# Final RMS norm and output tail redistributed over the engines, with the first PE work of layer 0 reordered

A Trainium2 kernel in raw Bass, reviewed for correctness before it was run.

## The reference

~~~python
import math
import jax, jax.numpy as jnp
from jax import lax
import numpy as np
D_MODEL = 1024
BATCH = 1
SEQ = 256
DEPTH = 2
HEAD_DIM = 64
ROPE_THETA = 10000.0
EPS = 1e-6
SWA_WIDTH = D_MODEL // 2
SWA_Q_HEADS = SWA_WIDTH // HEAD_DIM
SWA_KV_HEADS = SWA_Q_HEADS // 4
SWA_GROUP = SWA_Q_HEADS // SWA_KV_HEADS
WINDOW = 128
BLOCK = 128
DIFF_V_DIM = 2 * HEAD_DIM
DIFF_WIDTH = D_MODEL - SWA_WIDTH
DIFF_HEADS = DIFF_WIDTH // DIFF_V_DIM
MIX_WIDTH = SWA_WIDTH + DIFF_WIDTH
COL_QA = SWA_Q_HEADS * HEAD_DIM
COL_KA = SWA_KV_HEADS * HEAD_DIM
COL_VA = SWA_KV_HEADS * HEAD_DIM
COL_QD = DIFF_HEADS * 2 * HEAD_DIM
COL_KD = DIFF_HEADS * 2 * HEAD_DIM
COL_VD = DIFF_HEADS * DIFF_V_DIM
IN_COLS = COL_QA + COL_KA + COL_VA + COL_QD + COL_KD + COL_VD
SPLITS = [COL_QA, COL_QA + COL_KA, COL_QA + COL_KA + COL_VA,
          COL_QA + COL_KA + COL_VA + COL_QD,
          COL_QA + COL_KA + COL_VA + COL_QD + COL_KD]
D_FF = 3584
N_EXPERTS = 8
TOP_K = 2
MOE_ROWS = 256
N_DENSE = (DEPTH + 1) // 2
N_MOE = DEPTH // 2
N_MOD = 6
kernel_name = "hybrid_swa_sink_diffattn_moe_adaln_encoder"
def rms_norm(x, g):
    xf = x.astype(jnp.float32)
    y = xf * lax.rsqrt(jnp.mean(xf * xf, axis=-1, keepdims=True) + EPS)
    return (y * g.astype(jnp.float32)).astype(x.dtype)
def rope_tables(positions):
    inv = 1.0 / (ROPE_THETA ** (jnp.arange(0, HEAD_DIM, 2, dtype=jnp.float32) / HEAD_DIM))
    ang = positions.astype(jnp.float32)[..., None] * inv
    return jnp.cos(ang)[:, :, None, :], jnp.sin(ang)[:, :, None, :]
def apply_rope(t, cos, sin):
    t1, t2 = jnp.split(t.astype(jnp.float32), 2, axis=-1)
    return jnp.concatenate([t1 * cos - t2 * sin, t2 * cos + t1 * sin], axis=-1).astype(t.dtype)
def window_attention(q, k, v, sink):
    B, S = q.shape[0], q.shape[1]
    nb = S // BLOCK
    qb = q.reshape(B, nb, BLOCK, SWA_KV_HEADS, SWA_GROUP, HEAD_DIM)
    def band(t):
        tb = t.reshape(B, nb, BLOCK, SWA_KV_HEADS, HEAD_DIM)
        tp = jnp.pad(tb, ((0, 0), (1, 1), (0, 0), (0, 0), (0, 0)))
        return jnp.concatenate([tp[:, :-2], tp[:, 1:-1], tp[:, 2:]], axis=2)
    kb, vb = band(k), band(v)
    q_pos = jnp.arange(S).reshape(nb, BLOCK)
    k_pos = (jnp.arange(nb)[:, None] - 1) * BLOCK + jnp.arange(3 * BLOCK)[None, :]
    kp = k_pos[:, None, :]
    valid = (jnp.abs(q_pos[:, :, None] - kp) <= WINDOW) & (kp >= 0) & (kp < S)
    s = jnp.einsum('bnqhgd,bnkhd->bnhgqk', qb, kb,
                   preferred_element_type=jnp.float32) * (HEAD_DIM ** -0.5)
    s = jnp.where(valid[None, :, None, None], s, -jnp.inf)
    sk = sink.astype(jnp.float32).reshape(1, 1, SWA_KV_HEADS, SWA_GROUP, 1, 1)
    m = jnp.maximum(s.max(axis=-1, keepdims=True), sk)
    p = jnp.exp(s - m)
    p = p / (p.sum(axis=-1, keepdims=True) + jnp.exp(sk - m))
    o = jnp.einsum('bnhgqk,bnkhd->bnqhgd', p.astype(v.dtype), vb)
    return o.reshape(B, S, SWA_WIDTH)
def diff_attention(q, k, v, lam, subln_g, lambda_init):
    B, S = q.shape[0], q.shape[1]
    nb = S // BLOCK
    qb = jnp.moveaxis(q.reshape(B, nb, BLOCK, DIFF_HEADS, 2, HEAD_DIM), 1, 0)
    def one_block(q_blk):
        s = jnp.einsum('bqhcd,bkhcd->bhcqk', q_blk, k,
                       preferred_element_type=jnp.float32) * (HEAD_DIM ** -0.5)
        p = jax.nn.softmax(s, axis=-1)
        a = p[:, :, 0] - lam * p[:, :, 1]
        return jnp.einsum('bhqk,bkhe->bqhe', a.astype(v.dtype), v)
    o = lax.map(one_block, qb)
    o = jnp.moveaxis(o, 0, 1).reshape(B, S, DIFF_HEADS, DIFF_V_DIM)
    o = rms_norm(o, subln_g) * (1.0 - lambda_init)
    return o.reshape(B, S, DIFF_WIDTH)
def token_mixer(h, cos, sin, w_in, w_out, sink, lq1, lk1, lq2, lk2, subln_g, lambda_init):
    B, S = h.shape[0], h.shape[1]
    proj = h @ w_in
    qa, ka, va, qd, kd, vd = jnp.split(proj, SPLITS, axis=-1)
    qa = apply_rope(qa.reshape(B, S, SWA_Q_HEADS, HEAD_DIM), cos, sin)
    ka = apply_rope(ka.reshape(B, S, SWA_KV_HEADS, HEAD_DIM), cos, sin)
    va = va.reshape(B, S, SWA_KV_HEADS, HEAD_DIM)
    qd = apply_rope(qd.reshape(B, S, 2 * DIFF_HEADS, HEAD_DIM), cos, sin).reshape(B, S, DIFF_HEADS, 2, HEAD_DIM)
    kd = apply_rope(kd.reshape(B, S, 2 * DIFF_HEADS, HEAD_DIM), cos, sin).reshape(B, S, DIFF_HEADS, 2, HEAD_DIM)
    vd = vd.reshape(B, S, DIFF_HEADS, DIFF_V_DIM)
    lam = (jnp.exp(jnp.sum(lq1.astype(jnp.float32) * lk1.astype(jnp.float32)))
           - jnp.exp(jnp.sum(lq2.astype(jnp.float32) * lk2.astype(jnp.float32))) + lambda_init)
    ya = window_attention(qa, ka, va, sink)
    yd = diff_attention(qd, kd, vd, lam, subln_g, lambda_init)
    return jnp.concatenate([ya, yd], axis=-1) @ w_out
def swiglu(h, w_gate, w_up, w_down):
    return (jax.nn.silu(h @ w_gate) * (h @ w_up)) @ w_down
def moe_swiglu(h, router_w, w_gate, w_up, w_down):
    B, S, D = h.shape
    xt = h.reshape(-1, D)
    N = xt.shape[0]
    logits = jnp.dot(xt, router_w, preferred_element_type=jnp.float32)
    top_val, top_idx = lax.top_k(logits, TOP_K)
    top_w = jax.nn.softmax(top_val, axis=-1)
    flat_e = top_idx.reshape(-1)
    flat_tok = jnp.repeat(jnp.arange(N, dtype=jnp.int32), TOP_K)
    flat_w = top_w.reshape(-1)
    order = jnp.argsort(flat_e)
    sorted_e = flat_e[order]
    counts = jnp.bincount(flat_e, length=N_EXPERTS)
    starts = jnp.cumsum(counts) - counts
    padded = (counts + MOE_ROWS - 1) // MOE_ROWS * MOE_ROWS
    pad_ends = jnp.cumsum(padded)
    pad_starts = pad_ends - padded
    dest = pad_starts[sorted_e] + jnp.arange(N * TOP_K) - starts[sorted_e]
    P = (N * TOP_K + MOE_ROWS - 1) // MOE_ROWS * MOE_ROWS + N_EXPERTS * MOE_ROWS
    n_chunks = P // MOE_ROWS
    buf_tok = jnp.full((P,), N, jnp.int32).at[dest].set(flat_tok[order])
    buf_w = jnp.zeros((P,), jnp.float32).at[dest].set(flat_w[order])
    chunk_e = jnp.minimum(jnp.searchsorted(pad_ends, jnp.arange(n_chunks) * MOE_ROWS, side='right'),
                          N_EXPERTS - 1)
    xs = xt[jnp.minimum(buf_tok, N - 1)].reshape(n_chunks, MOE_ROWS, D)
    def expert_block(args):
        xc, e = args
        return swiglu(xc, w_gate[e], w_up[e], w_down[e])
    ys = lax.map(expert_block, (xs, chunk_e)).reshape(P, D)
    out = jnp.zeros((N, D), ys.dtype).at[buf_tok].add(ys * buf_w[:, None].astype(ys.dtype), mode='drop')
    return out.reshape(B, S, D)
def setup_inputs(seed: int = 0) -> dict:
    key = jax.random.key(seed)
    ks = jax.random.split(key, 24)
    f32 = jnp.float32
    nrm = lambda k, shape, s: jax.random.normal(k, shape, f32) * s
    D, F, E = D_MODEL, D_FF, N_EXPERTS
    return {
        "x": nrm(ks[0], (BATCH, SEQ, D), 1.0),
        "c": nrm(ks[1], (BATCH, D), 1.0),
        "positions": jnp.broadcast_to(jnp.arange(SEQ, dtype=jnp.int32)[None, :], (BATCH, SEQ)),
        "ada_w": nrm(ks[2], (DEPTH, D, N_MOD * D), D ** -0.5),
        "ada_b": nrm(ks[3], (DEPTH, N_MOD * D), 0.02),
        "norm_mix_g": 1.0 + nrm(ks[4], (DEPTH, D), 0.02),
        "norm_ffn_g": 1.0 + nrm(ks[5], (DEPTH, D), 0.02),
        "w_in": nrm(ks[6], (DEPTH, D, IN_COLS), D ** -0.5),
        "w_out": nrm(ks[7], (DEPTH, MIX_WIDTH, D), MIX_WIDTH ** -0.5),
        "sink": nrm(ks[8], (DEPTH, SWA_Q_HEADS), 0.5),
        "lam_q1": nrm(ks[9], (DEPTH, HEAD_DIM), 0.1),
        "lam_k1": nrm(ks[10], (DEPTH, HEAD_DIM), 0.1),
        "lam_q2": nrm(ks[11], (DEPTH, HEAD_DIM), 0.1),
        "lam_k2": nrm(ks[12], (DEPTH, HEAD_DIM), 0.1),
        "subln_g": 1.0 + nrm(ks[13], (DEPTH, DIFF_V_DIM), 0.02),
        "ffn_w_gate": nrm(ks[14], (N_DENSE, D, F), D ** -0.5),
        "ffn_w_up": nrm(ks[15], (N_DENSE, D, F), D ** -0.5),
        "ffn_w_down": nrm(ks[16], (N_DENSE, F, D), F ** -0.5),
        "router_w": nrm(ks[17], (N_MOE, D, E), D ** -0.5),
        "moe_w_gate": nrm(ks[18], (N_MOE, E, D, F), D ** -0.5),
        "moe_w_up": nrm(ks[19], (N_MOE, E, D, F), D ** -0.5),
        "moe_w_down": nrm(ks[20], (N_MOE, E, F, D), F ** -0.5),
        "final_g": 1.0 + nrm(ks[21], (D,), 0.02),
    }
def reference(x, c, positions, ada_w, ada_b, norm_mix_g, norm_ffn_g, w_in, w_out, sink,
              lam_q1, lam_k1, lam_q2, lam_k2, subln_g, ffn_w_gate, ffn_w_up, ffn_w_down,
              router_w, moe_w_gate, moe_w_up, moe_w_down, final_g):
    cos, sin = rope_tables(positions)
    c_act = jax.nn.silu(c)
    for layer in range(DEPTH):
        mod = c_act @ ada_w[layer] + ada_b[layer]
        sh_m, sc_m, g_m, sh_f, sc_f, g_f = [t[:, None, :] for t in jnp.split(mod, N_MOD, axis=-1)]
        lambda_init = 0.8 - 0.6 * math.exp(-0.3 * layer)
        h = rms_norm(x, norm_mix_g[layer]) * (1.0 + sc_m) + sh_m
        x = x + g_m * token_mixer(h, cos, sin, w_in[layer], w_out[layer], sink[layer],
                                  lam_q1[layer], lam_k1[layer], lam_q2[layer], lam_k2[layer],
                                  subln_g[layer], lambda_init)
        h = rms_norm(x, norm_ffn_g[layer]) * (1.0 + sc_f) + sh_f
        if layer % 2 == 0:
            i = layer // 2
            y = swiglu(h, ffn_w_gate[i], ffn_w_up[i], ffn_w_down[i])
        else:
            i = layer // 2
            y = moe_swiglu(h, router_w[i], moe_w_gate[i], moe_w_up[i], moe_w_down[i])
        x = x + g_f * y
    return rms_norm(x, final_g)
_drawn_inputs = setup_inputs
def setup_inputs(seed=0):
    import zlib
    import numpy as np
    out = dict(_drawn_inputs(seed))
    spreads = {}
    factors = {'norm_mix_g': 2.72,
     'sink': 64.0,
     'lam_q1': 4.274,
     'lam_q2': 2.974,
     'subln_g': 3.343,
     'final_g': 7.581}
    for name, (base, spread) in spreads.items():
        noise = np.random.default_rng([zlib.crc32(name.encode()), seed]).standard_normal(out[name].shape)
        drawn = base * np.exp(spread * noise) if base else spread * noise
        out[name] = __import__('jax').numpy.asarray(drawn.astype(out[name].dtype))
    for name, factor in factors.items():
        out[name] = (out[name] * factor).astype(out[name].dtype)
    return out
~~~

## The kernel before

This version passed the check below.

Parts that the change does not touch are left out, as marked.

~~~python
import collections
import math
from contextlib import ExitStack
import numpy as np
import concourse.bass as bass
from concourse import mybir
ALU = mybir.AluOpType
ACT = mybir.ActivationFunctionType
AX_X = mybir.AxisListType.X
F32 = mybir.dt.float32
F32R = mybir.dt.float32r
I32 = mybir.dt.int32
U32 = mybir.dt.uint32
P = 128
D = 1024
SEQ = 256
DEPTH = 2
NT = SEQ // P
KD = D // P
HEAD = 64
HALF = HEAD // 2
EPS = 1e-6
N_WIN = 8
N_DIFF = 4
WIN_WIDTH = 512
IN_COLS = 2304
D_FF = 3584
BLOCK = 512
NB = D_FF // BLOCK
HB = BLOCK // 2
N_EXP = 8
MAX_OVER = 5
SCALE = HEAD ** -0.5
MASKED = -1e30
ROUNDER = 12582912.0
TWO_PI_PARTS = (6.28125, 0.0019350051879882812, 3.0199159819567e-07)
CH = 4096
PART = CH // 2
PARTS = 6
IN_CHUNKS = 5
OUT_CHUNKS = 2
ADA_CHUNKS = 12
RING = 3
SPARE = (RING, RING + 1)
ADA_FIRST = 4
ADA_LATER = [[(0, n) for n in range(ADA_FIRST, ADA_CHUNKS)], [(1, n) for n in range(8, ADA_CHUNKS)]]
ADA_STEP = [[0, 1, 2, 3, 4, 5, 6, 7], [0, 1, 2, 3]]
ADA_BLOCKS = (1, 2, 3, 4)
ADA_SLOTS = (1, 2)
# ... lines 50 to 55 left out
IN_PARTS, OUT_PARTS = 2 * IN_CHUNKS, 2 * OUT_CHUNKS
IN_BASE = [0, IN_PARTS + OUT_PARTS + NB * PARTS]
OUT_BASE = [b + IN_PARTS for b in IN_BASE]
FF_BASE = [b + OUT_PARTS for b in OUT_BASE]
UNITS = 16
PAIRS = UNITS // 2
IN_ORDER = [(0, 0), (1, 0), (0, 1), (1, 1)] + [(c, t) for c in range(2, IN_CHUNKS) for t in range(NT)]
IN_BANK = [0, 1, 2, 3, 4, 5, 6, 7, 0, 1]
OUT_ORDER = [(0, 0), (1, 0), (0, 1), (1, 1)]
OUT_BANK = {(0, 0): 2, (1, 0): 4, (0, 1): 3, (1, 1): 5}
VECS = 7 * KD
LEAD = [(s, a) for s in range(2) for a in (1, 0)]
LEAD_BANK = [(0, 1), (4, 6)]
LEAD_UNITS = [0, 2, 1, 3]
LOGIT_BANK = (4, 6)
TURNS = 2 * NT
TURN_BANK = [[4, 5, 6, 7], [4, 5, 6, 7], [0, 1, 2, 3]]
NPH = 2
WIDE = (2048, 1536)
COL = (512, 384)
HU = 256
KINDS = ("gate", "up", "down")
CHUNKS = KD
DOWN_RUNS = (((0, 2), (2, 2)), ((0, 2), (2, 1)))
J = [sum(r for _, r in runs) for runs in DOWN_RUNS]
RAWS = 18
EARLY = 4
FIRST_USE = tuple(2 * r + h for r in (0, 1, 3, 5, 2, 4, 6, 7, 8) for h in range(2))
SLOT_RANK = (0, 5, 1, 6, 3, 7, 2, 4)
SLOT_PASSES = ("A", "X", "ABX", "X", "AX", "X", "AB", "A")
GROUPS = ((0,), (1,), (2, 3), (4,), (5, 6), (7,))
OVER_PASSES = "AB"
PASS_ROWS = {"A": 64, "B": 64, "X": 32}
SLOT_CAP = [sum(PASS_ROWS[c] for c in passes) for passes in SLOT_PASSES]
SLOT_BASE = [sum(SLOT_CAP[:s]) for s in range(N_EXP)]
OVER_BASE = sum(SLOT_CAP)
OVER_CAP = 128
LAST = N_EXP - 1
GROUP_OF = [j for j, group in enumerate(GROUPS) for s in group]
GROUP_CAP = [sum(SLOT_CAP[s] for s in group) for group in GROUPS]
GROUP_BASE = [SLOT_BASE[group[0]] for group in GROUPS]
MOST = max(GROUP_CAP)
GROUP_AT = [0, max(GROUP_CAP[0::2])]
ROWS_WIDE = GROUP_AT[1] + max(GROUP_CAP[1::2])
UNIT_BANKS = {"A": (0, 1), "B": (2, 3), "X": (4,)}
DOWN_AT = ({"A": (5, 0)}, {"X": (7, 0)}, {"A": (5, 0), "B": (6, 0), "X": (7, 0)}, {"X": (7, HU)},
           {"A": (5, 0), "X": (7, 0)}, {"X": (7, 0)}, {"A": (5, 0), "B": (6, 0)}, {"A": (5, 0)})
SHARES_BANK = (3,)
DOWN_FREE = (0, 0, 2, 0, 4, 5, 5, 7)
OVER_DOWN_AT = {"A": (5, 0), "B": (6, 0)}
GATHER_BANKS = ((2,), (0, 1, 2, 3), (0, 1), (2, 3, 6), (4,))
FIRST_GATHER = (2, 3, 6, 7)
OVER_GATHER = (2, 3)
STEPS = [(s, n) for group in GROUPS for n in range(NPH) for s in group]
# ... lines 110 to 122 left out
LAST_DOWN = tuple(range(0, CHUNKS, 2)) + tuple(range(1, CHUNKS, 2))
# ... lines 124 to 141 left out
CHUNK_PLAN = plan_chunks()
N_CHUNKS = len(CHUNK_PLAN)
UNITS_BEFORE = [sum(len(units_of(SLOT_PASSES[s])) for s, _ in STEPS[:p]) for p in range(len(STEPS))]
# ... lines 145 to 151 left out
OVER_ORDER = ([(kind, 0, i) for kind in ("gate", "up") for i in range(CHUNKS)]
# ... lines 153 to 155 left out
OVER_CHUNKS = len(OVER_ORDER)
OVER_RING = 8
ADD_AT = {(1, 1): 0, (3, 0): 1, (4, 0): 2, (5, 0): 3, (6, 0): 4, (LAST, 1): 5}
ADD_SLOTS = ((0,), (1,), (2,), (3,), (4,), (5, 6), (LAST,))
ADD_BANKS = ((5, 6, 5, 6), (0, 1, 2, 3), (2, 3, 5, 6), (0, 1, 2, 3), (4, 5, 6, 4), (2, 3, 6, 7))
ADD_QUARTERS = ((0, 2), (1, 3))
TOGETHER = len(ADD_BANKS) - 1
OVER_AT = (1, 1)
OVER_CHUNK = ("down", *step_before(*OVER_AT)[0], 0)
ROW_IDS = [(s, c) for s in range(N_EXP) for c in SLOT_PASSES[s]]
LAST_BANK = (2, 3, 6, 7)
ROPE_GROUPS = [[(0, 8, 0)], [(0, 2, 4), (256, 4, 6)], [(0, 8, 8)], [(0, 4, 12)], []]
V_GROUPS = [[], [(128, 128, 0)], [], [(256, 256, 128)], [(0, 256, 384)]]
QK_TILES = 14
# ... lines 170 to 193 left out
class OverSlot:
# ... lines 195 to 215 left out
    def used(self, *chunk):
        return self.s * OVER_CHUNKS + (OVER_ORDER.index(chunk) + 1)
def tiles_of(n):
    return (1, 0) if n == 2 * DEPTH else (0, 1)
class Count:
# ... lines 221 to 259 left out
def build(nc, x_in, c_in, positions, inv_freq, ada_w, ada_b, mix_g, ffn_g, w_in, w_out, sink,
# ... lines 261 to 263 left out
    with ExitStack() as ctx:
# ... lines 265 to 274 left out
        W = place("weights", [P, RING, CH], F32, at_raw)
# ... lines 276 to 307 left out
        E = place("E", [P, 2, 4, SEQ], F32, at + 5120)
        tmp = place("tmp", [P, 2, 512], F32, at + 9216)
        tmp_row = place("tmp_row", [P, 2, 512], F32, at + 13312)
        PT = place("PT", [P, 2, 4, P], F32, at + 13312)
# ... lines 312 to 358 left out
        by_rank = place("by_rank", [P, 2, N_EXP], F32)
        modc = place("modc", [P, DEPTH, 6, KD], F32)
        A = place("A", [P, DEPTH, 2, KD], F32)
        half_neg = place("half_neg", [P, 8], F32)
        ssq = place("ssq", [P, NT], F32)
        ms = place("ms", [P, NT], F32)
        rstd = place("rstd", [P, NT], F32)
        ssq_d = place("ssq_d", [P, NT * N_DIFF], F32)
        ms_d = place("ms_d", [P, NT * N_DIFF], F32)
# ... lines 368 to 433 left out
        ps = ctx.enter_context(nc.psum_tensor("ps", [P, 8, 512], F32))
        def sem(name):
            return ctx.enter_context(nc.semaphore(name))
# ... lines 437 to 447 left out
        gate_mix, gate_ff = sem("gate_mix"), sem("gate_ff")
        sq_done, ms_done, rstd_done, xn_done = sem("sq_done"), sem("ms_done"), sem("rstd_done"), sem("xn_done")
        tr_ps, tr_copied, tr_hi, tr_lo = sem("tr_ps"), sem("tr_copied"), sem("tr_hi"), sem("tr_lo")
        proj_ps, rope_done = sem("proj_ps"), sem("rope_done")
        qkT_ps, qkT_even, qkT_odd = sem("qkT_ps"), sem("qkT_even"), sem("qkT_odd")
        s_ps, max_done, exp_done, probs_done = sem("s_ps"), sem("max_done"), sem("exp_done"), sem("probs_done")
        pt_ps, pt_done, o_ps, o_done = sem("pt_ps"), sem("pt_done"), sem("o_ps"), sem("o_done")
        dsq_done, dms_done, drstd_done, mix_done = sem("dsq_done"), sem("dms_done"), sem("drstd_done"), sem("mix_done")
        wo_ps, x_mixed = sem("wo_ps"), sem("x_mixed")
        gu_ps, silu_done, act_done = sem("gu_ps"), sem("silu_done"), sem("act_done")
        at_ps, at_hi, at_lo = sem("at_ps"), sem("at_hi"), sem("at_lo")
        x_ffn, tile_ps = sem("x_ffn"), sem("tile_ps")
        router_ready, shift_ps, logit_ps = sem("router_ready"), sem("shift_ps"), sem("logit_ps")
        logit_copied, logit_rows = sem("logit_copied"), sem("logit_rows")
        ffn_sq, xt_ps, xt_done = sem("ffn_sq"), sem("xt_ps"), sem("xt_done")
        first_gathered, first_rows = sem("first_gathered"), sem("first_rows")
        gap_ready, gap_exp, chosen_ready, pos_ps = (
            sem("gap_ready"), sem("gap_exp"), sem("chosen_ready"), sem("pos_ps"))
        dve_step, out_ready, out_written = sem("dve_step"), sem("out_ready"), sem("out_written")
        m_loaded = [sem(f"m_loaded{i}") for i in range(RAWS)]
        y_last, half_sq, x_in_bank = sem("y_last"), sem("half_sq"), sem("x_in_bank")
        def signals(name, loaded):
            return Signals(loaded, *(sem(name + what) for what in Signals._fields[1:]))
        over_less, over_picked = sem("over_less"), sem("over_picked")
        main = signals("m_", m_loaded)
        over = signals("o_", [sem(f"o_loaded{i}") for i in range(OVER_RING)])
        spread_ready, spread_ps, spread_done = sem("spread_ready"), sem("spread_ps"), sem("spread_done")
        pick_ready, summed, added, last_ps = sem("pick_ready"), sem("summed"), sem("added"), sem("last_ps")
        over_pick, over_summed, over_added = sem("over_pick"), sem("over_summed"), sem("over_added")
        over_marked = sem("over_marked")
        def bias_loads(layer, rounds):
            src = ada_b[layer].rearrange("(r g n) -> g r n", r=3, g=4)
            return [(modrow[32 * g:32 * g + 32, rounds, :], src[g][rounds].partition_broadcast(32))
                    for g in range(4)]
        row_loads = [
            (vecrows[0:KD, :], c_in[0].rearrange("(k p) -> k p", p=P)),
            (vecrows[KD:3 * KD, :], mix_g.rearrange("l (k p) -> (l k) p", p=P)),
# ... lines 485 to 496 left out
        CONSTS = 16 * len(const_loads)
        SETUP = 10
# ... lines 499 to 512 left out
        def unit_act(c, b, n):
            return m_actX[:, 0:COL[n]] if c == "X" else m_act[:, 2 * (c == "B") + b, 0:COL[n]]
        def unit_turned(z, c, b, n):
            return maTX[:, 0:J[n], :] if c == "X" else maT[:, z.turned_half(c, n), 4 * b:4 * b + J[n], :]
# ... lines 517 to 563 left out
        COLUMN_ROUNDS = [(), ((0, 1, 6), (0, 2, 7)), ((1, 0, 7),), ((1, 1, 6), (1, 2, 7))]
        NEW_KINDS = [[], [(0, (2, 6))], [(1, (0, 2))], [(1, (2, 6))]]
        @block.sync
        def _(sp):
# ... lines 568 to 702 left out
            for dst, src in row_loads:
                sp.dma_start(dst, src).then_inc(rows_loaded, 16)
            lead_ada(0)
            lead_ada(1)
            lead_columns_in(0, 0)
            lead_columns_in(0, 1)
            lead_ada(2)
            lead_columns_in(1, 0)
            lead_ada(3)
            lead_columns_in(1, 1)
            mixer(0)
            sp.wait_ge(ada_used, ADA_CHUNKS)
            dense()
            mixer(1)
            experts()
            for i in range(2 * NT):
                t, cols = tiles_of(2 * DEPTH)[i // 2], slice(512 * (i % 2), 512 * (i % 2) + 512)
                sp.wait_ge(out_ready, i + 1)
                sp.dma_start(out[0, t * P:t * P + P, cols], xn[:, t, cols]).then_inc(out_written, 16)
            sp.wait_ge(out_written, 16 * 2 * NT)
        @block.gpsimd
        def _(pool):
            pool.memset(ident[:], 0.0).then_inc(setup_done, 1)
            pool.memset(mask[:], 0.0).then_inc(setup_done, 1)
            pool.memset(ones[:], 1.0).then_inc(setup_done, 1)
            pool.memset(half_neg[:], -0.5).then_inc(setup_done, 1)
            pool.wait_ge(setup_done, 4)
            pool.affine_select(out=ident[:], in_=ident[:], compare_op=ALU.not_equal, fill=1.0, base=0,
                               pattern=[[-1, P]], channel_multiplier=1).then_inc(setup_done, 1)
            pool.affine_select(out=before[:], in_=ones[:], compare_op=ALU.is_gt, fill=0.0, base=0,
                               pattern=[[1, P]], channel_multiplier=-1).then_inc(setup_done, 1)
            pool.affine_select(out=mask[:, 0, P:], in_=mask[:, 0, P:], compare_op=ALU.is_ge, fill=MASKED,
                               base=0, pattern=[[-1, P]], channel_multiplier=1).then_inc(setup_done, 1)
            pool.affine_select(out=mask[:, 1, :P], in_=mask[:, 1, :P], compare_op=ALU.is_ge, fill=MASKED,
                               base=0, pattern=[[1, P]], channel_multiplier=-1).then_inc(setup_done, 1)
            for r in range(N_EXP):
                s = SLOT_RANK.index(r)
                pool.memset(by_rank[:, 0, r:r + 1], float(SLOT_CAP[s]))
                pool.memset(by_rank[:, 1, r:r + 1], float(SLOT_BASE[s]))
            pool.iota(iota_row[:], pattern=[[1, MOST]], base=0, channel_multiplier=0,
                      allow_small_or_imprecise_dtypes=True).then_inc(setup_done, 1)
            pool.affine_select(out=tri[:], in_=ones[:, 0:(N_EXP + 1) * N_EXP].rearrange("p (e n) -> p e n", n=N_EXP),
                               compare_op=ALU.is_gt, fill=0.0, base=0, pattern=[[1, N_EXP + 1], [-1, N_EXP]],
                               channel_multiplier=0).then_inc(setup_done, 1)
            def norm(n):
                for i, t in enumerate(tiles_of(n)):
                    pool.wait_ge(ms_done, NT * n + i + 1)
                    pool.tensor_tensor(rstd[:, t:t + 1], ms[:, t:t + 1], half_neg[:, 0:1], ALU.pow).then_inc(
                        rstd_done, 1)
            def spread_gate(layer, which):
                r, done = 1 + which, (gate_mix, gate_ff)[which]
                pool.wait_ge(mod_ready, 3 * layer + r + 1)
                for h in range(2):
                    g = 2 * which + h
                    for j in range(4):
                        pool.dma_start(gate[32 * j:32 * j + 32, which, 512 * h:512 * h + 512],
                                       modrow[32 * g:32 * g + 32, r, :]).then_inc(done, 16)
            for layer in range(DEPTH):
                norm(2 * layer)
                if layer == 0:
                    pool.wait_ge(cols_ready, 1)
                    for dst, src in const_loads:
                        pool.dma_start(dst, src).then_inc(consts_loaded, 16)
                spread_gate(layer, 0)
                for t in range(NT):
                    pool.wait_ge(dms_done, NT * layer + t + 1)
                    four = slice(N_DIFF * t, N_DIFF * t + N_DIFF)
                    pool.tensor_tensor(rstd_d[:, four], ms_d[:, four], half_neg[:, four],
                                       ALU.pow).then_inc(drstd_done, 1)
                spread_gate(layer, 1)
                norm(2 * layer + 1)
            norm(4)
        @block.scalar
        def _(act):
            for t in range(NT):
                act.dma_start(x[:, t, :], x_in[0, t * P:t * P + P, :]).then_inc(x_loaded, 16)
            for dst, src in step_loads:
                act.dma_start(dst, src, allow_slow_non_contiguous=True).then_inc(steps_loaded, 16)
            act.wait_ge(rows_loaded, 16 * len(row_loads))
            act.activation(vecrows[0:KD, :], vecrows[0:KD, :], ACT.Silu).then_inc(vec_silu, 1)
            def high(q, wslot, hslot, off, n, loaded, freed):
                act.wait_ge(w_loaded[wslot], loaded)
                if not isinstance(freed, int) or freed > 0:
                    act.wait_ge(parts_used, freed)
                act.activation(halves(hslot)[0][:, off:off + n], W[:, wslot, off:off + n],
                               ACT.Copy).then_inc(hi_done, 1)
            def straight(kind, layer, c):
                for q, wslot, hslot, off, n, freed in straight_parts(kind, layer, c):
                    high(q, wslot, hslot, off, n, plan[(kind, layer, c)][2], freed)
            def square(n, i):
                done, first, step = ((x_loaded, 16 * NT, 0), (x_mixed, 2, 2), (x_ffn, 2, 2))[n]
                t = tiles_of(n)[i]
                act.wait_ge(done, first + i * step)
                act.activation(xn[:, t, :], x[:, t, :], ACT.Square, accum_out=ssq[:, t:t + 1]).then_inc(sq_done, 1)
            def ffn_square(i):
                t, h = i // 2, i % 2
                cols = slice(512 * h, 512 * h + 512)
                act.wait_ge(x_mixed, 5 + i)
                act.activation(xn[:, t, cols], x[:, t, cols], ACT.Square, scale=D ** -0.5,
                               accum_out=ssq_half[:, t, h:h + 1]).then_inc(ffn_sq, 1)
            def copy_x(i):
                act.wait_ge(xt_ps, i + 1)
                act.activation(token_part(xT, i), ps[:, i, :].rearrange("p (k n) -> p k n", k=4),
                               ACT.Copy).then_inc(xt_done, 1)
            def copy_logits(t):
                act.wait_ge(logit_ps, t + 1)
                act.activation(lgT[:, t, :], ps[:, LOGIT_BANK[t], 0:P], ACT.Copy).then_inc(logit_copied, 1)
            def last_square(i):
                t = tiles_of(2 * DEPTH)[i]
                act.wait_ge(last_ps, 2 * i + 2)
                act.activation(xn[:, t, :].rearrange("p (h n) -> p h n", h=2),
                               ps[:, LAST_BANK[2 * i]:LAST_BANK[2 * i] + 2, :], ACT.Square, scale=D ** -0.5,
                               accum_out=ssq[:, t:t + 1]).then_inc(half_sq, 1)
            def turned_high(n, i):
                if n % 3 == 1:
                    act.wait_ge(tr_ps, TURNS * n + i + 1)
                    src = turned_rows(n, i)
                else:
                    act.wait_ge(tr_copied, copied(n, i))
                    src = tmp_part(i)
                act.activation(token_part(hTh, i), src, ACT.Copy).then_inc(tr_hi, 1)
            def lead_turned_high(p):
                i = LEAD_UNITS[p]
                act.wait_ge(tr_copied, p + 1)
                act.activation(token_part(hTh, i), tmp_part(p), ACT.Copy).then_inc(tr_hi, 1)
            def lead_high(c, h):
                q, wslot, hslot, off, n, freed = list(straight_parts("in", 0, c))[h]
                act.wait_ge(half_loaded if h else w_loaded[2], 16 * c + 16)
                act.activation(halves(hslot)[0][:, off:off + n], W[:, wslot, off:off + n],
# ... lines 832 to 835 left out
            def attention(layer):
# ... lines 837 to 840 left out
                for j in range(PAIRS + 2):
                    if j in (5, 9):
                        t = j // 4 - 1
                        act.wait_ge(o_done, PAIRS * layer + 4 * t + 2)
                        for h in range(N_DIFF):
                            at = WIN_WIDTH + h * P
                            act.activation(qk[:, t, h * P:h * P + P], xn[:, t, at:at + P], ACT.Square,
                                           accum_out=ssq_d[:, N_DIFF * t + h:N_DIFF * t + h + 1]).then_inc(dsq_done, 1)
                    if j >= 2:
# ... lines 850 to 860 left out
                    if j < PAIRS:
                        u, q, par = PAIRS * layer + j, j % 4, j % 2
                        act.wait_ge(max_done, u + 1)
                        for n in range(4):
                            e = act.activation(E[:, par, n, :], score_rows(par)[:, n, :], ACT.Exp,
                                               bias=negm[:, q, n:n + 1], scale=SCALE, accum_out=sums[:, q, n:n + 1])
                        if pair(2 * j) < 4:
                            e = act.activation(sinke[:, q, :], sinkm[:, q, :], ACT.Exp)
# ... lines 869 to 941 left out
            def modulated_rows(sig, count, at, n, banks):
                act.wait_ge(sig.gathered, count)
                for k in range(KD):
                    a = act.activation(hX[:, k, at:at + n], gathered_at(n, banks, k), ACT.Identity,
                                       bias=modc[:, 1, 3, k:k + 1], scale=A[:, 1, 1, k:k + 1])
                a.then_inc(sig.rows, 1)
            def modulated_group(j, banks):
                modulated_rows(main, j, GROUP_AT[j % 2], GROUP_CAP[j], banks)
            def step(s, n):
# ... lines 951 to 960 left out
                if (s, n) == (LAST, NPH - 1):
                    act.wait_ge(added, 2 * TOGETHER + 2)
                    for i in range(2 * NT):
                        t, h = tiles_of(2 * DEPTH)[i // 2], i % 2
                        act.activation(ps[:, LAST_BANK[i], :], x[:, t, 512 * h:512 * h + 512],
                                       ACT.Copy).then_inc(x_in_bank, 1)
                turned_units(main, z, n)
# ... lines 968 to 978 left out
            def experts():
                act.wait_ge(gate_ff, 8 * 16 * DEPTH)
                for k in range(KD):
                    if k % 2 == 0:
                        act.wait_ge(first_gathered, k // 2 + 1)
                    a = act.activation(hX[:, k, 0:GROUP_CAP[0]], first_row(k), ACT.Identity,
                                       bias=modc[:, 1, 3, k:k + 1], scale=A[:, 1, 1, k:k + 1])
                    if k % 2:
                        a.then_inc(first_rows, 1)
# ... lines 988 to 1003 left out
            for c in range(2, IN_CHUNKS):
                straight("in", 0, c)
                if c == 3:
                    for dst, src in bias_loads(0, slice(1, 3)):
                        act.dma_start(dst, src).then_inc(bias_loaded, 16)
            act.wait_ge(lam_dot, 1)
            act.activation(lame[:], lams[:], ACT.Exp).then_inc(lam_exp, 1)
            straight("out", 0, 0)
            act.dma_start(rw[:], router_w[0].rearrange("(k p) e -> p k e", p=P)).then_inc(late_loaded, 16)
            act.dma_start(fing[:], final_g.partition_broadcast(P)).then_inc(late_loaded, 16)
            act.wait_ge(cols_ps, 1)
            act.wait_ge(bias_loaded, 64)
            for dst, src in bias_loads(1, slice(0, 1)):
                act.dma_start(dst, src).then_inc(bias_loaded, 16)
            attention(0)
# ... lines 1019 to 1029 left out
            act.wait_ge(gate_ff, 8 * 16)
            for dst, src in bias_loads(1, slice(1, 3)):
                act.dma_start(dst, src).then_inc(bias_loaded, 16)
            turned_high(2, 0)
# ... lines 1034 to 1045 left out
            attention(1)
            straight("out", 1, 1)
            turned_high(4, 2)
            turned_high(4, 3)
            for i in range(2 * NT):
                if i == 2 * NT - 1:
                    copy_logits(0)
                ffn_square(i)
                copy_x(i)
            copy_logits(1)
            act.wait_ge(gap_ready, 1)
            act.activation(edl[:], dlt[:], ACT.Exp).then_inc(gap_exp, 1)
            experts()
            for i in range(NT):
                last_square(i)
        @block.vector
        def _(dve):
            step = Count(dve_step)
            def then(instruction):
                dve.wait_ge(dve_step, step.mark(instruction))
            def low(q, wslot, hslot, off, n):
                at = slice(off, off + n)
                hi, lo = halves(hslot)
                dve.wait_ge(hi_done, q + 1)
                dve.tensor_tensor(lo[:, at], W[:, wslot, at], hi[:, at].bitcast(F32),
                                  ALU.subtract).then_inc(lo_done, 1)
            def straight(kind, layer, c):
                for q, wslot, hslot, off, n, _ in straight_parts(kind, layer, c):
                    low(q, wslot, hslot, off, n)
            def low_of(kind, layer, c, h):
                low(*list(straight_parts(kind, layer, c))[h][:-1])
# ... lines 1077 to 1097 left out
            def differences():
                dve.wait_ge(consts_loaded, CONSTS)
                for i in range(2):
                    then(dve.tensor_tensor(lamv[:, 2 * i, :], lamv[:, 2 * i, :], lamv[:, 2 * i + 1, :], ALU.mult))
                    last = dve.reduce_sum(lams[:, i, :], lamv[:, 2 * i, :].rearrange("p (l n) -> p l n", l=DEPTH), AX_X)
                last.then_inc(lam_dot, 1)
                dve.wait_ge(lam_exp, 1)
                then(dve.tensor_tensor(neglam[:], lame[:, 1, :], lame[:, 0, :], ALU.subtract))
                for layer in range(DEPTH):
                    start = 0.8 - 0.6 * math.exp(-0.3 * layer)
                    dve.tensor_scalar(neglam[:, layer:layer + 1], neglam[:, layer:layer + 1], -start, None, ALU.add)
# ... lines 1109 to 1125 left out
            def lead_round(n):
                rows, block, cols = lead_block(n)
                s, a = LEAD[n]
                dve.wait_ge(ada_used, n + 1)
# ... lines 1130 to 1132 left out
                else:
                    dve.wait_ge(lead_turned, n + 1)
                at = slice(4 * s, 4 * s + 4)
                b = (5 + a) * KD + 4 * s
                i = dve.tensor_tensor(modc[:, 0, a, at], cols.rearrange("p (g x) -> p g x", x=32)[:, :, 0],
                                      vcols[:, b:b + 4], ALU.add)
                if n == 3:
# ... lines 1140 to 1177 left out
            def mean_square(n, i):
                t = tiles_of(n)[i]
                dve.wait_ge(sq_done, NT * n + i + 1)
                dve.tensor_scalar(ms[:, t:t + 1], ssq[:, t:t + 1], 1.0 / D, EPS, ALU.mult, ALU.add).then_inc(ms_done, 1)
            def normal(n, i):
                t = tiles_of(n)[i]
                dve.wait_ge(rstd_done, NT * n + i + 1)
                dve.tensor_scalar(xn[:, t, :], x[:, t, :], rstd[:, t:t + 1], None, ALU.mult).then_inc(xn_done, 1)
            def turned_copy(n, i):
                layer, f, q = n // 3, 1 if n % 3 else 0, i % 2
# ... lines 1188 to 1319 left out
            def mixed(layer, n):
# ... lines 1321 to 1326 left out
                then(dve.tensor_tensor(tmp_row[:, n % 2, :], ps[:, OUT_BANK[(c, t)], :], gate[:, 0, cols], ALU.mult))
                dve.tensor_tensor(x[:, t, cols], x[:, t, cols], tmp_row[:, n % 2, :], ALU.add).then_inc(x_mixed, 1)
            def low_part(base, b, i):
                low(b * PARTS + (base + i), i // 2, i // 2, (i % 2) * PART, PART)
# ... lines 1331 to 1491 left out
            def added_rows(e):
                for half, quarters in enumerate(ADD_QUARTERS):
                    dve.wait_ge(summed, 2 * e + half + 1)
                    for i, q in enumerate(quarters):
                        cols = slice(HU * q, HU * q + HU)
                        a = dve.tensor_tensor(x[:, :, cols], x[:, :, cols], ps[:, ADD_BANKS[e][2 * half + i], :].rearrange(
                            "p (t n) -> p t n", t=NT), ALU.add)
                    a.then_inc(added, 1)
# ... lines 1500 to 1524 left out
            def over_shares(o):
# ... lines 1526 to 1534 left out
                for q in range(4):
                    cols = slice(HU * q, HU * q + HU)
                    a = dve.tensor_tensor(x[:, :, cols], x[:, :, cols], ps[:, q, :].rearrange("p (t n) -> p t n", t=NT),
                                          ALU.add)
                a.then_inc(over_added, 1)
# ... lines 1540 to 1561 left out
            def gates_of_rows():
                dve.wait_ge(gate_ff, 8 * 16 * DEPTH)
                for h in range(2):
                    rows = slice(HEAD * h, HEAD * h + HEAD)
                    dve.tensor_copy(gate2[rows, :], gate[rows, 1, 512 * h:512 * h + 512])
                for q in range(4):
                    rows = slice(32 * q, 32 * q + 32)
                    i = dve.tensor_copy(gateX[rows, :], gate[rows, 1, HU * q:HU * q + HU])
                then(i)
            def experts():
                rows_of_tokens()
                expert_table()
                for s, n in STEPS:
                    step_of(s, n)
                dve.wait_ge(main.used, MainSlot(LAST).used("down", NPH - 1, CHUNKS - 1))
                dve.tensor_tensor(ysb[:, 0, :], ps[:, 5, :], gate2[:], ALU.mult).then_inc(y_last, 1)
            def last_slot():
                last_mean(0)
                for i in range(NT):
                    t = tiles_of(2 * DEPTH)[i]
                    dve.wait_ge(rstd_done, NT * 2 * DEPTH + i + 1)
                    for h in range(2):
                        cols = slice(512 * h, 512 * h + 512)
                        dve.scalar_tensor_tensor(out=xn[:, t, cols], in0=ps[:, LAST_BANK[2 * i + h], :],
                                                 scalar=rstd[:, t:t + 1], in1=fing[:, cols], op0=ALU.mult,
                                                 op1=ALU.mult).then_inc(out_ready, 1)
                        if i == 0 and h == 0:
                            last_mean(1)
            def last_mean(i):
                t = tiles_of(2 * DEPTH)[i]
                dve.wait_ge(half_sq, i + 1)
                dve.tensor_scalar(ms[:, t:t + 1], ssq[:, t:t + 1], EPS, None, ALU.add).then_inc(ms_done, 1)
            def dense_out(t):
                if t == 0:
                    dve.wait_ge(gate_ff, 8 * 16)
                    dve.wait_ge(tile_ps, 1)
                else:
                    dve.wait_ge(parts_used, FF_BASE[0] + NB * PARTS)
                for h in range(2):
                    cols = slice(512 * h, 512 * h + 512)
                    then(dve.tensor_tensor(tmp_row[:, h, :], ps[:, 2 * t + h, :], gate[:, 1, cols], ALU.mult))
                    dve.tensor_tensor(x[:, t, cols], x[:, t, cols], tmp_row[:, h, :], ALU.add).then_inc(x_ffn, 1)
            def ffn_mean(t):
                dve.wait_ge(ffn_sq, 2 * t + 2)
                dve.tensor_scalar(ms[:, t:t + 1], ssq_half[:, t, 1:2], ssq_half[:, t, 0:1], EPS,
                                  ALU.add, ALU.add).then_inc(ms_done, 1)
            def router():
                dve.wait_ge(late_loaded, 32)
# ... lines 1610 to 1613 left out
            def chosen_of(t):
                dve.wait_ge(logit_rows, t + 1)
                dve.wait_ge(rstd_done, NT * 3 + t + 1)
                then(dve.scalar_tensor_tensor(out=lg[:, t, :], in0=ps[:, LOGIT_BANK[t], 2 * P:2 * P + N_EXP], scalar=rstd[:, t:t + 1],
                                              in1=shift_logits[:], op0=ALU.mult, op1=ALU.add))
                then(dve.max(mv[:, t, :], lg[:, t, :]))
# ... lines 1620 to 1789 left out
            dve.reduce_sum(group_sum[:], ident[:].rearrange("p (g x) -> p x g", x=32)[:, 0:N_EXP, :], AX_X)
            dve.wait_ge(gate_mix, 8 * 16 * DEPTH)
            mixed(1, 0)
            turned_low(4, 2)
# ... lines 1794 to 1811 left out
        def _(pe):
# ... lines 1813 to 1828 left out
            def keep_wide(n, bank):
                for _ in range(n):
                    pe.matmul(ps[:, bank, :], ident[:], fing[:, 0:512], start=True, stop=True)
            def lead_chunk(n):
                s, a = LEAD[n]
                slot, _, loaded = plan[("ada", 0, n)]
# ... lines 1835 to 1844 left out
            def lead_columns(n):
# ... lines 1846 to 1848 left out
                else:
                    pe.wait_ge(lead_mod, n + 1)
                pe.transpose(cols, block, ident[:]).then_inc(cols_ps if n == 3 else lead_turned, 1)
            def lead_project(q, units):
                hslot = q // 2
# ... lines 1854 to 2122 left out
            def first_gather(i):
                n = GROUP_CAP[0]
                if i == 0:
                    pe.wait_ge(xn_done, 2 * (DEPTH + 1) + 2)
                    pe.wait_ge(main.pick, 1)
                for k in (2 * i, 2 * i + 1):
# ... lines 2129 to 2210 left out
            def rows_to_tokens(z, c, t, q, bank, start, stop):
# ... lines 2212 to 2214 left out
                else:
                    rows = slice(HEAD * (q // 2), HEAD * (q // 2) + HEAD)
                    y = ysb[rows, z.down_at[c][0] - 5, HU * (q % 2):HU * (q % 2) + HU]
                return pe.matmul(ps[:, bank, HU * t:HU * t + HU], pickT[c][rows, t, :], y, start=start, stop=stop,
# ... lines 2219 to 2314 left out
            def experts():
                first_gather(0)
                first_gather(1)
                for s, n in STEPS:
                    step(s, n)
                pe.wait_ge(pick_ready, TOGETHER + 2)
                pe.wait_ge(x_in_bank, 4)
                pe.wait_ge(y_last, 1)
                for i in range(4):
                    t, h = tiles_of(2 * DEPTH)[i // 2], i % 2
                    rows = slice(HEAD * h, HEAD * h + HEAD)
                    pe.matmul(ps[:, LAST_BANK[i], :], pickT["A"][rows, t, :], ysb[rows, 0, :],
                              start=False, stop=True, skip_group_check=True).then_inc(last_ps, 1)
            pe.wait_ge(setup_done, SETUP)
            pe.wait_ge(vec_silu, 1)
            pe.transpose(ps[:, 3, 0:VECS], vecrows[:], ident[0:VECS, 0:VECS]).then_inc(vec_ps, 1)
            pe.wait_ge(vec_cols, 1)
            lead_chunk(0)
            for i in range(TURNS):
                turn_rows_of(0, i)
            lead_columns(0)
            lead_chunk(1)
            lead_columns(1)
            keep(18, 2)
            lead_project(0, IN_ORDER[0:3])
            lead_chunk(2)
            lead_project(0, IN_ORDER[3:4])
            lead_columns(2)
            lead_project(1, IN_ORDER[0:2])
            lead_chunk(3)
            lead_columns(3)
            lead_project(1, IN_ORDER[2:4])
            lead_project(2, IN_ORDER[0:4])
            lead_project(3, IN_ORDER[0:4])
            pe.wait_ge(cols_ready, 1)
            for c, t in IN_ORDER[4:]:
# ... lines 2351 to 2401 left out
_INS = ["x", "c", "positions", "inv_freq", "ada_w", "ada_b", "norm_mix_g", "norm_ffn_g", "w_in", "w_out",
        "sink", "lam_q1", "lam_k1", "lam_q2", "lam_k2", "subln_g", "ffn_w_gate", "ffn_w_up", "ffn_w_down",
        "router_w", "moe_w_gate", "moe_w_up", "moe_w_down", "final_g"]
def kernel(**inputs):
# ... lines 2406 to 2411 left out
    for name in _INS:
        a = np.ascontiguousarray(data[name])
        arrays[f"in_{name}_dram"] = a
        args.append(nc.dram_tensor(f"in_{name}_dram", a.shape, mybir.dt.from_np(a.dtype), kind="ExternalInput").ap())
    out = nc.dram_tensor("out_0_dram", (1, SEQ, D), F32, kind="ExternalOutput").ap()
# ... lines 2417 to 2420 left out
~~~

## The change

The change shortens the kernel's tail. VectorE multiplies the finished PSUM rows by `fing` while ScalarE is still squaring them, and GpSimd computes both the mean with epsilon and the inverse root. Only a per-row scale by `rstd` is then left: ScalarE applies it to the first tile and issues that tile's store itself, while VectorE scales the second tile and SP stores it in two halves. At the start, the four `turn_rows_of(0, i)` calls, which transpose the normalised input, move ahead of the first adaLN chunk, so that PE can work while that chunk is still loading.

~~~diff
--- before.py
+++ after.py
@@ -465,8 +465,9 @@
             sem("gap_ready"), sem("gap_exp"), sem("chosen_ready"), sem("pos_ps"))
         dve_step, out_ready, out_written = sem("dve_step"), sem("out_ready"), sem("out_written")
         m_loaded = [sem(f"m_loaded{i}") for i in range(RAWS)]
         y_last, half_sq, x_in_bank = sem("y_last"), sem("half_sq"), sem("x_in_bank")
+        by_final, last_ms, last_rstd, tile_ready = sem("by_final"), sem("last_ms"), sem("last_rstd"), sem("tile_ready")
         def signals(name, loaded):
             return Signals(loaded, *(sem(name + what) for what in Signals._fields[1:]))
         over_less, over_picked = sem("over_less"), sem("over_picked")
         main = signals("m_", m_loaded)
@@ -714,13 +715,14 @@
             sp.wait_ge(ada_used, ADA_CHUNKS)
             dense()
             mixer(1)
             experts()
-            for i in range(2 * NT):
-                t, cols = tiles_of(2 * DEPTH)[i // 2], slice(512 * (i % 2), 512 * (i % 2) + 512)
-                sp.wait_ge(out_ready, i + 1)
+            t = tiles_of(2 * DEPTH)[1]
+            for h in range(2):
+                cols = slice(512 * h, 512 * h + 512)
+                sp.wait_ge(out_ready, h + 1)
                 sp.dma_start(out[0, t * P:t * P + P, cols], xn[:, t, cols]).then_inc(out_written, 16)
-            sp.wait_ge(out_written, 16 * 2 * NT)
+            sp.wait_ge(out_written, 16 * 3)
         @block.gpsimd
         def _(pool):
             pool.memset(ident[:], 0.0).then_inc(setup_done, 1)
             pool.memset(mask[:], 0.0).then_inc(setup_done, 1)
@@ -770,9 +772,14 @@
                     pool.tensor_tensor(rstd_d[:, four], ms_d[:, four], half_neg[:, four],
                                        ALU.pow).then_inc(drstd_done, 1)
                 spread_gate(layer, 1)
                 norm(2 * layer + 1)
-            norm(4)
+            for i in range(NT):
+                t = tiles_of(2 * DEPTH)[i]
+                pool.wait_ge(half_sq, i + 1)
+                pool.tensor_scalar(ms[:, t:t + 1], ssq[:, t:t + 1], EPS, None, ALU.add).then_inc(last_ms, 1)
+                pool.wait_ge(last_ms, i + 1)
+                pool.tensor_tensor(rstd[:, t:t + 1], ms[:, t:t + 1], half_neg[:, 0:1], ALU.pow).then_inc(last_rstd, 1)
         @block.scalar
         def _(act):
             for t in range(NT):
                 act.dma_start(x[:, t, :], x_in[0, t * P:t * P + P, :]).then_inc(x_loaded, 16)
@@ -809,11 +816,18 @@
                 act.activation(lgT[:, t, :], ps[:, LOGIT_BANK[t], 0:P], ACT.Copy).then_inc(logit_copied, 1)
             def last_square(i):
                 t = tiles_of(2 * DEPTH)[i]
                 act.wait_ge(last_ps, 2 * i + 2)
-                act.activation(xn[:, t, :].rearrange("p (h n) -> p h n", h=2),
+                act.activation(m_act[:, 2 * i:2 * i + 2, :],
                                ps[:, LAST_BANK[2 * i]:LAST_BANK[2 * i] + 2, :], ACT.Square, scale=D ** -0.5,
                                accum_out=ssq[:, t:t + 1]).then_inc(half_sq, 1)
+            def first_out():
+                t = tiles_of(2 * DEPTH)[0]
+                act.wait_ge(by_final, 2)
+                act.wait_ge(last_rstd, 1)
+                act.activation(xn[:, t, :], xn[:, t, :], ACT.Identity, scale=rstd[:, t:t + 1]).then_inc(tile_ready, 1)
+                act.wait_ge(tile_ready, 1)
+                act.dma_start(out[0, t * P:t * P + P, :], xn[:, t, :]).then_inc(out_written, 16)
             def turned_high(n, i):
                 if n % 3 == 1:
                     act.wait_ge(tr_ps, TURNS * n + i + 1)
                     src = turned_rows(n, i)
@@ -1057,8 +1071,9 @@
             act.activation(edl[:], dlt[:], ACT.Exp).then_inc(gap_exp, 1)
             experts()
             for i in range(NT):
                 last_square(i)
+            first_out()
         @block.vector
         def _(dve):
             step = Count(dve_step)
             def then(instruction):
@@ -1575,23 +1590,23 @@
                     step_of(s, n)
                 dve.wait_ge(main.used, MainSlot(LAST).used("down", NPH - 1, CHUNKS - 1))
                 dve.tensor_tensor(ysb[:, 0, :], ps[:, 5, :], gate2[:], ALU.mult).then_inc(y_last, 1)
             def last_slot():
-                last_mean(0)
                 for i in range(NT):
-                    t = tiles_of(2 * DEPTH)[i]
-                    dve.wait_ge(rstd_done, NT * 2 * DEPTH + i + 1)
                     for h in range(2):
-                        cols = slice(512 * h, 512 * h + 512)
-                        dve.scalar_tensor_tensor(out=xn[:, t, cols], in0=ps[:, LAST_BANK[2 * i + h], :],
-                                                 scalar=rstd[:, t:t + 1], in1=fing[:, cols], op0=ALU.mult,
-                                                 op1=ALU.mult).then_inc(out_ready, 1)
-                        if i == 0 and h == 0:
-                            last_mean(1)
-            def last_mean(i):
-                t = tiles_of(2 * DEPTH)[i]
-                dve.wait_ge(half_sq, i + 1)
-                dve.tensor_scalar(ms[:, t:t + 1], ssq[:, t:t + 1], EPS, None, ALU.add).then_inc(ms_done, 1)
+                        by_final_g(i, h)
+                dve.wait_ge(last_rstd, 2)
+                t = tiles_of(2 * DEPTH)[1]
+                for h in range(2):
+                    cols = slice(512 * h, 512 * h + 512)
+                    dve.wait_ge(by_final, 3 + h)
+                    dve.tensor_scalar(xn[:, t, cols], xn[:, t, cols], rstd[:, t:t + 1], None,
+                                      ALU.mult).then_inc(out_ready, 1)
+            def by_final_g(i, h):
+                t, cols = tiles_of(2 * DEPTH)[i], slice(512 * h, 512 * h + 512)
+                dve.wait_ge(last_ps, 2 * i + h + 1)
+                dve.tensor_tensor(xn[:, t, cols], ps[:, LAST_BANK[2 * i + h], :], fing[:, cols],
+                                  ALU.mult).then_inc(by_final, 1)
             def dense_out(t):
                 if t == 0:
                     dve.wait_ge(gate_ff, 8 * 16)
                     dve.wait_ge(tile_ps, 1)
@@ -2328,11 +2343,11 @@
             pe.wait_ge(setup_done, SETUP)
             pe.wait_ge(vec_silu, 1)
             pe.transpose(ps[:, 3, 0:VECS], vecrows[:], ident[0:VECS, 0:VECS]).then_inc(vec_ps, 1)
             pe.wait_ge(vec_cols, 1)
-            lead_chunk(0)
             for i in range(TURNS):
                 turn_rows_of(0, i)
+            lead_chunk(0)
             lead_columns(0)
             lead_chunk(1)
             lead_columns(1)
             keep(18, 2)
~~~

## The check

The check is the build for the chip, then a run in the instruction-level simulator with its race detector on. The run must end, and the outputs must be finite and agree with the reference within bounds. The ways it can end:

A. it passes
B. a data race: two accesses to the same memory (SBUF, PSUM or DRAM) that nothing orders, a PSUM bank conflict among them
C. a semaphore race: a wait that different increments can meet, or an increment or clear that is not ordered with a wait and can change what the wait sees
D. deadlock or hang: instructions wait on each other for ever, whether the build finds the cycle, the simulator stops, or the run times out
E. NaN or inf turns up in an output or on the way
F. wrong values: finite, but they differ from the reference by more than the check allows
G. a read of memory that was never written or still holds another tile's data, or an access out of bounds
H. the build refuses the kernel: no space, an operand or instruction that the hardware rules do not allow, or a check of the builder such as low-precision accumulation
I. the chip stops the program with an error

## The review, before the run

**PSUM banks 2, 3, 6 and 7 (highest risk).** PE finishes bank `LAST_BANK[i]` with `last_ps` = i+1.
- VectorE waits `last_ps, 2 * i + h + 1` and reads bank `LAST_BANK[2 * i + h]`, the same index. While it reads bank 2, PE may write bank 3, which is another bank.
- ScalarE waits `last_ps, 2 * i + 2` and reads both banks of the tile. No PE write to a bank is left when either reader starts on it.
- The two readers are not ordered against each other. After `last_ps` 2, VectorE may read bank 2 or 3 while ScalarE squares banks 2 and 3; banks 6 and 7 repeat this. The old code ordered them through `half_sq` and `rstd_done`.
- Both accesses are reads, so values cannot change under ordinary race rules. The Trainium skill's PSUM page, however, says that on silicon two engines reading one bank and quadrant collide too. A checker that applies that rule to reads would report it here.

**xn.** The square no longer dumps into `xn`; it writes `m_act[:, 2 * i:2 * i + 2, :]`.
- `by_final_g` is therefore the first writer of `xn` in the tail. PE's gathers from `xn` precede `last_ps` in PE order.
- ScalarE's in-place scale of tile 1 waits `by_final, 2` and `last_rstd, 1`.
- VectorE's scale of tile 0 waits `last_rstd, 2` and `by_final, 3 + h`, which covers its own earlier write.
- Both stores wait: `tile_ready, 1` on ScalarE, `out_ready, h + 1` on SP.

**m_act.** `unit_act` uses indices 0 to 3 and up to 512 columns, so two [2, 512] dumps fit. Its last VectorE writes and PE reads precede `y_last` and then `last_ps`, which ScalarE has waited for.

**ms, rstd, ssq.**
- GpSimd waits `half_sq, i + 1`, writes `ms`, waits its own `last_ms, i + 1`, then writes `rstd`.
- The earlier VectorE write of `ms` was met by `ms_done` 8 in `norm(3)`. Earlier readers of `rstd` lie behind `y_last`, `last_ps` and `half_sq`.

**Counts.**
- `half_sq` 2, `last_ms` 2, `last_rstd` 2, `by_final` 4, `tile_ready` 1 and `out_ready` 2 all meet their waits, each from one engine.
- `out_written` gets 16 from ScalarE's queue and 32 from SP's. The only wait is for the total, 48, so no subset of increments can pass it.
- `ms_done` and `rstd_done` now stop at 8. The waits for 9 and 10 shown in the code are gone.

**Deadlock in the tail.** ScalarE issues both squares before `first_out`. GpSimd depends only on those, and VectorE's four products depend only on PE. There is no cycle.

**Reordered PE start.** The turns now hold back `lead_chunk(0)`, so nothing leading to `xn_done` may need `ada_used` 1.
- `lead_round(0)` waits `ada_used, n + 1` and then `lead_turned, n + 1`. That second signal comes from `lead_columns(0)`, which already followed the turns in the passing version. Had VectorE run `lead_round(0)` before its normalisations, the old order would have stuck, so they come first.
- ScalarE's squares could only be trapped behind a later weight load. Its leading lines are partly hidden, but `x` is the first thing it loads.
- Turns use banks 4 to 7 and the first lead chunk uses bank 0 or 1. Bank 3 is drained by `vec_cols`.

**Operands and numerics.**
- `by_final_g` has one PSUM input. `fing` was awaited in `router()` through `late_loaded, 32`.
- The square keeps `scale=D ** -0.5`, so the accumulated sum is the mean and adding `EPS` is right.
- Multiplying by `fing` first changes only rounding. Identity with a per-partition scale already appears elsewhere in the kernel.

The place that deserves the least trust is the unordered pair of reads by `last_square` and `by_final_g` on the same banks. A detector that needs a write in a conflicting pair lets it through, and that looks the likelier behaviour.

A 0.66, B 0.23, C 0.02, D 0.04, E 0.01, F 0.01, G 0.01, H 0.01, I 0.01

Forecast: A.

## The result

The version failed with a data race.

~~~text
PsumBankConflict: PSUM bank conflict (core 0): Activation READ(ps) and the earlier DVE READ(ps) both use PSUM bank 2, partitions 0-31, and nothing orders them: the earlier instruction is DVE instruction #800 and engine Activation is only synchronized with DVE instructions through #799. Two engines may not access one 2048-byte PSUM bank within the same 32-partition quadrant at the same time, reads included and whether or not their bytes overlap (here partitions 0-127 on DVE and 0-127 on Activation): the bank is one single-ported RAM per partition and the hardware does not arbitrate. On trn2 the NEFF runs to completion and NRT reports TRAINIUM_NC_ERROR_TYPE_PSUM_COLLISION (NRT_EXEC_COMPLETED_WITH_ERR, code 1004), a colliding read can return corrupted data and a colliding Activation or DVE write is mostly dropped; measured for every pairing of a PE write, an Activation read or write and a DVE read or write in one block, clean across quadrants and across banks. Order the two with a semaphore wait, or put them on different banks. (neuron-cc's scheduler fences such pairs, in a pass concourse does not run; Tile serializes the accesses to each PSUM bank.)
Prior Instruction I-5067 : DVE TensorTensor wait:S[last_ps]>=1 out=[dt.float32@xn_77_set+1024:[[2048, 128], [1, 512]]] in=[dt.float32@ps_set+1024:[[4096, 128], [1, 512]], dt.float32@fing_89_set:[[1024, 128], [1, 512]]] op=AluOpType.mult  update:S[by_final]++1
Current Instruction I-3482 : ACT Activation wait:S[last_ps]>=2 out=[dt.float32@m_act_110_set:[[2048, 128], [1, 1024]], dt.float32@ssq_145_set+1:[[2, 128], [1, 1]]] in=[dt.float32@ps_set+1024:[[4096, 128], [1, 1024]], 0, 0.03125, 0] func=ActivationFunctionType.Square  update:S[half_sq]++1
~~~

## The repair

A later version passed the same check. Against the failing version:

~~~diff
--- before.py
+++ after.py
@@ -816,19 +816,19 @@
                 act.activation(lgT[:, t, :], ps[:, LOGIT_BANK[t], 0:P], ACT.Copy).then_inc(logit_copied, 1)
             def last_square(i):
                 t = tiles_of(2 * DEPTH)[i]
                 act.wait_ge(last_ps, 2 * i + 2)
                 act.activation(m_act[:, 2 * i:2 * i + 2, :],
                                ps[:, LAST_BANK[2 * i]:LAST_BANK[2 * i] + 2, :], ACT.Square, scale=D ** -0.5,
                                accum_out=ssq[:, t:t + 1]).then_inc(half_sq, 1)
             def first_out():
                 t = tiles_of(2 * DEPTH)[0]
-                act.wait_ge(by_final, 2)
+                act.wait_ge(by_final, 1)
                 act.wait_ge(last_rstd, 1)
                 act.activation(xn[:, t, :], xn[:, t, :], ACT.Identity, scale=rstd[:, t:t + 1]).then_inc(tile_ready, 1)
                 act.wait_ge(tile_ready, 1)
                 act.dma_start(out[0, t * P:t * P + P, :], xn[:, t, :]).then_inc(out_written, 16)
             def turned_high(n, i):
                 if n % 3 == 1:
                     act.wait_ge(tr_ps, TURNS * n + i + 1)
                     src = turned_rows(n, i)
                 else:
@@ -1585,33 +1585,30 @@
                 then(i)
             def experts():
                 rows_of_tokens()
                 expert_table()
                 for s, n in STEPS:
                     step_of(s, n)
                 dve.wait_ge(main.used, MainSlot(LAST).used("down", NPH - 1, CHUNKS - 1))
                 dve.tensor_tensor(ysb[:, 0, :], ps[:, 5, :], gate2[:], ALU.mult).then_inc(y_last, 1)
             def last_slot():
-                for i in range(NT):
-                    for h in range(2):
-                        by_final_g(i, h)
-                dve.wait_ge(last_rstd, 2)
-                t = tiles_of(2 * DEPTH)[1]
+                one, two = tiles_of(2 * DEPTH)
+                dve.wait_ge(half_sq, 1)
                 for h in range(2):
                     cols = slice(512 * h, 512 * h + 512)
-                    dve.wait_ge(by_final, 3 + h)
-                    dve.tensor_scalar(xn[:, t, cols], xn[:, t, cols], rstd[:, t:t + 1], None,
-                                      ALU.mult).then_inc(out_ready, 1)
-            def by_final_g(i, h):
-                t, cols = tiles_of(2 * DEPTH)[i], slice(512 * h, 512 * h + 512)
-                dve.wait_ge(last_ps, 2 * i + h + 1)
-                dve.tensor_tensor(xn[:, t, cols], ps[:, LAST_BANK[2 * i + h], :], fing[:, cols],
-                                  ALU.mult).then_inc(by_final, 1)
+                    a = dve.tensor_tensor(xn[:, one, cols], ps[:, LAST_BANK[h], :], fing[:, cols], ALU.mult)
+                a.then_inc(by_final, 1)
+                dve.wait_ge(last_rstd, 2)
+                for h in range(2):
+                    cols = slice(512 * h, 512 * h + 512)
+                    dve.scalar_tensor_tensor(out=xn[:, two, cols], in0=ps[:, LAST_BANK[2 + h], :],
+                                             scalar=rstd[:, two:two + 1], in1=fing[:, cols], op0=ALU.mult,
+                                             op1=ALU.mult).then_inc(out_ready, 1)
             def dense_out(t):
                 if t == 0:
                     dve.wait_ge(gate_ff, 8 * 16)
                     dve.wait_ge(tile_ps, 1)
                 else:
                     dve.wait_ge(parts_used, FF_BASE[0] + NB * PARTS)
                 for h in range(2):
                     cols = slice(512 * h, 512 * h + 512)
                     then(dve.tensor_tensor(tmp_row[:, h, :], ps[:, 2 * t + h, :], gate[:, 1, cols], ALU.mult))
~~~

## Which parts matter

Each of these was run through the same check:

- only the part of the repair at lines 825 to 825 (from `act.wait_ge(by_final, 2)`) of the failing version: failed with a data race, as before
- only the part of the repair at lines 1594 to 1608 (from `for i in range(NT):`) of the failing version: deadlocked ("DeadlockException: Deadlock detected! / simulate(): machine quiescent with 5 timeline(s) still parked — deadlock: /   core 0 I-12565: parked on SemWait { wait: SyncWait { sync_type: semaphore, id: 186, ant_name: Some("out_written"), wait_mode: sem_ge_imm, wait_value: Some(48), wait_reg: None }, receive_overhead_ns: 0 }")

## Why

**The two instructions.** `by_final_g` and `last_square` read the same PSUM banks, and no semaphore puts one before the other. With `DEPTH` 2, `tiles_of(2 * DEPTH)` is `(1, 0)`, so the first tile of the tail is tile 1.

- The prior instruction reads `ps_set+1024`. At 512 floats a bank, that is bank 2, `LAST_BANK[0]`. Its wait `last_ps>=1` is `2 * i + h + 1` with i=0 and h=0, so it is `by_final_g(0, 0)`.
- The current instruction reads 1024 floats from the same place, banks 2 and 3. Its wait `last_ps>=2` is `2 * i + 2` with i=0, and its accumulator goes to `ssq_145_set+1`, tile 1. It is `last_square(0)`.

**What orders what.** Both instructions wait only for PE.
- DVE's `y_last` increment reaches Activation through PE's `pe.wait_ge(y_last, 1)` and then `last_ps`.
- Nothing that `by_final_g` does reaches Activation before its square, because ScalarE first awaits `by_final` later, in `first_out`.
- This fits "only synchronized with DVE instructions through #799" if the `ysb` product is #799. The line that calls `last_slot` is left out, so that number is an inference.

**What the change removed.** In the passing version VectorE's first read of these banks came after `last_mean(0)`, which waited `half_sq, 1`, and then `rstd_done`. Its reads of banks 6 and 7 came after `last_mean(1)`, which waited `half_sq, 2`. The change moved the mean to GpSimd and made VectorE wait only for `last_ps`, so that order disappeared. By the code, banks 6 and 7 had the same gap; the tool names only bank 2.

**The repair.** The rewrite of `last_slot` is the cure.
- `dve.wait_ge(half_sq, 1)` puts VectorE's reads of banks 2 and 3 after the first square.
- `dve.wait_ge(last_rstd, 2)` now stands before the reads of banks 6 and 7. GpSimd produces that count only after `half_sq` 2, so these reads follow the second square.
- The second tile goes back to one `scalar_tensor_tensor` per half, straight from PSUM.

These are real semaphore edges between the readers, not a silenced check. The price is the overlap of product and square on the same banks.

The change to `act.wait_ge(by_final, 1)` does not touch the race. Run alone, it failed with a data race as before. It is needed because the new `last_slot` increments `by_final` once in all.

The rewrite alone deadlocked. In ScalarE's order `act.wait_ge(by_final, 2)` comes before the store that adds the third 16 to `out_written`, and no second increment of `by_final` exists. SP's final wait stands after its own two stores, which give 32. By the code, ScalarE waits for ever for `by_final` 2, and SP waits for 48. The message prints only SP's wait of the five parked timelines.

**Not involved.** The GpSimd mean and root, the dump into `m_act`, the stores split over ScalarE and SP, and the PE reorder at the start stay in the version that passed.

**Not settled.** A smaller repair would keep the four products and their `by_final` counts, and add `dve.wait_ge(half_sq, i + 1)` to `by_final_g`. This was not run.

## On a chip

It could do real harm on a chip. The Trainium skill's PSUM page reports that overlapping ScalarE and VectorE reads of one bank and quadrant raised `PSUM_COLLISION` in every measured execute (status 1004), mostly with wrong data for the readers, which here would reach `ssq` and `xn`. Whether these two reads overlap in time on a chip is not shown.

## The review in hindsight

The review found the exact pair: it said the two readers "are not ordered against each other", named banks 2 and 3, and noted that the old order through `half_sq` and `rstd_done` was gone. It made this the least trusted place, yet forecast A and gave B 0.23.

The wrong step was "A detector that needs a write in a conflicting pair lets it through, and that looks the likelier behaviour." Nothing in the code or the pages supports that rule for PSUM. The review had itself limited "Both accesses are reads, so values cannot change" to ordinary race rules, and its next sentence named the page's rule that reads collide too. The page also reports wrong data from such reads, but the forecast did not follow that rule.

The evidence was available before any run. `by_final_g` waits only for `last_ps`, `last_square` waits only for `last_ps`, and the passing version had kept the same readers apart through `half_sq`. An order that was removed between two engines on one bank should have decided the letter.

The other checks it recorded (counts, `xn`, `m_act`, the GpSimd chain, the reordered PE start) agree with the later passing version, which keeps those parts except the `by_final` scheme and the second tile's scaling.

## What to carry to other kernels

When a change lets two engines work on one matmul result at once, list every access to each PSUM bank and find the semaphore wait that orders each pair of accesses by different engines, reads against reads included. Waiting for the same PE signal orders each reader after PE, but not the readers against each other. When a dependency is moved to another engine, check which bank accesses the old wait also kept apart. When the number of increments changes, recheck every wait on that semaphore too: half of this repair, run alone, deadlocked.
